# A change to a kernel

A Trainium2 kernel in raw Bass. Each change is traced through the code before it is run; then its result is given, and at the end why.

## The inputs

From the reference program:

~~~python
D_MODEL = 1024
BATCH = 1
SEQ = 256
DEPTH = 2
CHUNK = 64
LEFT_CHUNKS = 8
BAND = (LEFT_CHUNKS + 1) * CHUNK
HEAD_DIM = 64
N_HEADS_A = 8
N_HEADS_C = 8
WIDTH_A = N_HEADS_A * HEAD_DIM
WIDTH_C = N_HEADS_C * HEAD_DIM
POOL_WINDOWS = (2, 4, 8, 16)
N_POOL_GROUPS = 4
POOL_GROUP_DIM = 128
WIDTH_B = N_POOL_GROUPS * POOL_GROUP_DIM
REL_CLIP = 128
N_REL = 2 * REL_CLIP + 1
N_BRANCHES = 3
D_FF = 2816
Q_BLOCK = 128
N_MOD = 9
EPS = 1e-6
NEG_INF = -1e30
SPLIT_SIZES = (WIDTH_A, WIDTH_A, WIDTH_A, WIDTH_B, WIDTH_C, WIDTH_C, WIDTH_C, N_HEADS_C, N_BRANCHES * D_MODEL)
D_IN = sum(SPLIT_SIZES)
SPLIT_POINTS = tuple(int(p) for p in np.cumsum(SPLIT_SIZES)[:-1])
HEADS_PER_GROUP = 8
DILATION_GROUPS = ((128, 1), (512, 4), (2048, 16))
N_GROUPS = len(DILATION_GROUPS)
N_ATTN_HEADS = N_GROUPS * HEADS_PER_GROUP
QKV_WIDTH = N_ATTN_HEADS * HEAD_DIM
ATTN_OUT = HEADS_PER_GROUP * HEAD_DIM
CONV_WIDTH = D_MODEL
CONV_K = 3
NUM_BUCKETS = 32
MAX_DISTANCE = 2048
BLOCK = 128
def setup_inputs(seed=0):
    out = dict(first_inputs(seed))
    for name, value in second_inputs(seed + 1).items():
        if name != "x":
            out[name + "_2"] = value
    return out
def setup_inputs(seed=0):
    import zlib
    import numpy as np
    out = dict(_drawn_inputs(seed))
    spreads = {}
    factors = {'qk_gain': 7.405, 'pool_scale': 3.37}
    for name, (base, spread) in spreads.items():
        noise = np.random.default_rng([zlib.crc32(name.encode()), seed]).standard_normal(out[name].shape)
        drawn = base * np.exp(spread * noise) if base else spread * noise
        out[name] = __import__('jax').numpy.asarray(drawn.astype(out[name].dtype))
    for name, factor in factors.items():
        out[name] = (out[name] * factor).astype(out[name].dtype)
    return out
~~~

## The kernel

This version passes the check below. Parts that the changes do not touch are left out, as marked.

~~~python
from contextlib import ExitStack
import numpy as np
import concourse.bass as bass
from concourse import mybir
F32 = mybir.dt.float32
F32R = mybir.dt.float32r
ALU = mybir.AluOpType
ACT = mybir.ActivationFunctionType
AX_X = mybir.AxisListType.X
P = 128
D = 1024
S = 256
TT = S // P
DEPTH = 2
D_FF = 2816
HEAD = 64
# ... lines 17 to 27 left out
LAST = len(BLOCKS) - 1
PARTS = tuple(c // 256 for c in BLOCKS)
# ... lines 30 to 46 left out
G_A, WA, WC, WO_A = 20, 28, 30, 32
# ... lines 48 to 60 left out
WCONV, G_B, WATTN, WO_B = 22, 38, 42, 44
# ... lines 62 to 75 left out
QKG, POOLS, CONVW, CVEC, PARAMS = 0, 8, 16, 64, 80
ID, UPTO, ONES, CAUSAL, CONSTS = 0, 128, 256, 384, 640
class Signal:
    def __init__(self, sem, per, start=0):
        self.sem, self.start = sem, start
        self.base = [start + sum(per[k] for k in STAGES[:s]) for s in range(len(STAGES) + 1)]
    def at(self, s, k):
        return self.base[s] + k
def build(nc, t, out):
    ctx = ExitStack()
    with ctx:
        def sb(name, shape, dt=F32):
            return ctx.enter_context(nc.sbuf_tensor(name, shape, dt))
        def ps(name, shape):
            return ctx.enter_context(nc.psum_tensor(name, shape, F32))
        def signal(name, f=0, a=0, b=0, start=0):
            return Signal(ctx.enter_context(nc.semaphore(name)), {"f": f, "a": a, "b": b}, start)
# ... lines 93 to 98 left out
        raw = sb("raw", [P, RAW, 2048])
        w_both = sb("w_both", [P, SLOTS, 2, 2048], F32R)
        ada_sum = sb("ada_sum", [P, 512])
        y = sb("y", [P, 8, 2, S], F32R)
        scale_all = sb("scale_all", [P, D])
        shift_all = sb("shift_all", [P, D])
        gate_all = sb("gate_all", [P, D])
# ... lines 106 to 111 stand in the diff
        seed = sb("seed", [P, 512])
        c_act = sb("c_act", [P, 2, 8])
        squares = sb("squares", [P, TT, 2])
        var = sb("var", [P, TT])
        root = sb("root", [P, TT])
        rstd = sb("rstd", [P, TT])
        head_sq = sb("head_sq", [P, TT, 8])
# ... lines 119 to 132 stand in the diff
        y_high, y_low = y[:, :, 0, :], y[:, :, 1, :]
        f_high, f_low = f_both[:, :, 0, :], f_both[:, :, 1, :]
        ident = const[:, ID:ID + P]
        ones = const[:, ONES:ONES + P]
        upto = const[:, UPTO:UPTO + S]
        causal = const[:, CAUSAL:CAUSAL + S]
        flat = lambda a: a.rearrange("p a b -> p (a b)")
# ... lines 140 to 142 left out
        bank = [ps(f"bank{i}", [P, 512]) for i in range(4)]
        acc = ps("acc", [P, 2048])
        small, stat = bank[2], bank[3]
# ... lines 146 to 149 left out
        def tokens(tt):
            return slice(P * tt, P * tt + P)
# ... lines 152 to 179 left out
        for s, kind in enumerate(STAGES):
# ... lines 181 to 226 left out
        qk_ready = signal("qk_ready", 0, 8, 12)
        f_split = signal("f_split", 0, 2, 0)
# ... lines 229 to 234 stand in the diff
        copied_c = signal("copied_c", 0, 0, 4)
        conv_in = signal("conv_in", 0, 0, 4)
        conv_ready = signal("conv_ready", 0, 0, 4)
        conv_times = signal("conv_times", 0, 0, 4)
        conv_high = signal("conv_high", 0, 0, 4)
        conv_split = signal("conv_split", 0, 0, 4)
        heads = {"a": 16, "b": 8}
        scores_done = signal("scores_done", 0, 32, 16)
        logits_ready = signal("logits_ready", 0, 32, 16)
# ... lines 244 to 249 left out
        y_ready = signal("y_ready", 0, 16, 8)
# ... lines 251 to 255 left out
        const_landed = signal("const_landed")
        x_landed = signal("x_landed")
        table_landed = signal("table_landed")
# ... lines 259 to 280 left out
        block = ctx.enter_context(nc.Block())
# ... lines 282 to 329 left out
        for s, kind in enumerate(STAGES):
# ... lines 331 to 344 left out
        def _(sp):
# ... lines 346 to 371 left out
            def load_gain(s):
                sp.wait_ge(normed.sem, normed.at(s, 4))
                sp.dma_start(scale_all[:, :], t["gains"][s + 1, :].partition_broadcast(P)).then_inc(gain_landed.sem, 16)
# ... lines 375 to 395 left out
        def _(act):
# ... lines 397 to 511 left out
            def attention(s, copy_gate, gates_from):
                kind, l = STAGES[s], (s // 3) % 2
                wide, turns, count = {"a": P, "b": 3 * P}[kind], TURNS[kind], HEADS[kind]
                def bias_load(i):
                    src = table_groups[i // 4][i % 4] if kind == "b" else table_rows[l * 20 + i]
                    dst = bias_t[:, i % 2, :]
                    dst = dst.rearrange("p (g n) -> p g n", g=3) if kind == "b" else dst[:, 0:S]
                    act.dma_start(dst, src).then_inc(bias_landed[i % 2].sem, 16)
                def out_part(m):
                    act.wait_ge(out_done.sem, out_done.at(s, m + 1))
                    tile, r0 = m // 2, HEAD * (m % 2)
                    activate(y_high[r0:r0 + HEAD, tile, :], small[r0:r0 + HEAD, S:2 * S], ACT.Copy
                             ).then_inc(y_high_ready.sem, 1)
                act.wait_ge(table_stored.sem, 160 if kind == "b" else 80 * (l + 1))
                for i in range(2):
                    bias_load(i)
                for i in range(count + VALUE_STEP[kind]):
                    if kind == "b" and i >= VALUE_STEP[kind]:
                        out_part(i - VALUE_STEP[kind])
                    m = i - TURN_STEP[kind]
                    if 0 <= m < count:
                        o = 576 * (m % 2) if kind == "a" else 0
                        for part in range(turns):
                            n = turns * m + part
                            w = 3 * wide // turns
                            act.wait_ge(turned_done.sem, turned_done.at(s, n + 1))
                            activate(probs_t[:, o + w * part:o + w * part + w], turned[n % 2][:, 0:w], ACT.Copy
                                     ).then_inc(turned_ready.sem, 1)
                    if i < count:
                        for half, logits in enumerate(logit_places(kind, i)):
                            c = 2 * (i % 2) + half
                            act.wait_ge(logits_ready.sem, logits_ready.at(s, 2 * i + half + 1))
                            activate(logits, logits, ACT.Exp, bias=neg_top[:, c:c + 1], accum_out=total[:, c:c + 1]
                                     ).then_inc(exp_ready.sem, 1)
                        if i + 2 < 8:
                            bias_load(i + 2)
                    if kind == "a" and i >= VALUE_STEP[kind]:
                        out_part(i - VALUE_STEP[kind])
                    if i % 4 == 3 and i < count:
                        copy_gate(i // 4, 0)
                    if i % 2 == 0 and 0 < i <= count:
                        if i % 4 == 0:
                            copy_gate(i // 4 - 1, 1)
                        high(s, gates_from + i // 2 - 1 + 4)
            def sigmoid(s, k):
                g = proj_f[:, 4096 + 2048 * k:6144 + 2048 * k]
                act.wait_ge(taken.sem, taken.at(s + 1, 0))
                activate(g, g, ACT.Sigmoid).then_inc(gates_ready.sem, 1)
# ... lines 560 to 567 left out
            def mixer_a(s):
# ... lines 569 to 584 left out
                def heads_out(i, tt):
# ... lines 586 to 588 left out
                    activate(proj[:, 4 * i:4 * i + 4, tokens(tt)], fours(bank[BANK_A[j] + tt][:, :]), ACT.Copy,
                             scale=params[:, gain:gain + 1]).then_inc(qk_ready.sem, 1)
# ... lines 591 to 605 left out
                act.dma_start(proj_f[:, 1536:2048].rearrange("p (g e) -> p g e", g=4),
                              t["w_pool"].rearrange("l g c e -> l c g e")[l]).then_inc(side_landed.sem, 16)
# ... lines 608 to 613 left out
                for k in range(4, G_A):
# ... lines 615 to 618 left out
                    if k == 6:
                        for g in range(4):
                            act.wait_ge(pool_y_done.sem, pool_y_done.at(s, 1))
                            activate(y_high[:, g, :], acc[:, 512 * g + S:512 * g + 2 * S], ACT.Copy,
                                     scale=params[:, POOLS + 4 * l + g:POOLS + 4 * l + g + 1]
                                     ).then_inc(pool_high.sem, 1)
                    if k in (8, 10, 14, 16):
                        i = (8, 10, 14, 16).index(k)
                        for tt in range(TT):
                            heads_out(i, tt)
                    if k in (7, 9, 13, 15):
                        i = (7, 9, 13, 15).index(k)
                        for tt in range(TT):
# ... lines 632 to 638 stand in the diff
                        j = k // 2
                        for tt in range(TT):
                            block_ready(j, tt)
# ... lines 642 to 651 stand in the diff
                attention(s, copy_gate, G_A)
                sigmoid(s, 0)
# ... lines 654 to 657 left out
            def mixer_b(s):
                def block_ready(j, tt):
                    if tt == 0:
                        act.wait_ge(part_done.sem, part_done.at(s, j + 1))
                    else:
                        wait_used(s, 2 * j + 1 if j < 5 else G_B + 2 * (j - 5) + 1)
# ... lines 664 to 680 left out
                for k in range(4, G_B):
# ... lines 682 to 684 left out
                    if 10 <= k < 18 and k % 2 == 0:
# ... lines 686 to 689 left out
                        activate(temp[:, 0:512], bank[(k - 10) % 4][:, :], ACT.Copy).then_inc(copied_c.sem, 1)
# ... lines 691 to 695 left out
                    if 26 <= k:
                        i = k - 26
                        wait_used(s, k)
                        activate(flat(proj[:, 2 * i:2 * i + 2, :]), bank[i % 4][:, :], ACT.Copy,
                                 scale=HEAD ** -0.5 if i < 6 else 1.0).then_inc(qk_ready.sem, 1)
# ... lines 701 to 715 left out
            act.dma_start(scale_all[:, :], t["gains"][0, :].partition_broadcast(P)).then_inc(gain_landed.sem, 16)
            for half, dst in enumerate(first_bias):
                act.dma_start(dst, t["bias_ada"][0:1, 1024 * half:1024 * half + 1024]).then_inc(rows_landed.sem, 16)
            act.dma_start(tok_f[0:16, P - 1:P - 1 + REL], t["rel_rows"]).then_inc(table_landed.sem, 16)
# ... lines 720 to 727 stand in the diff
            for i in range(4):
                g = params[:, QKG + 2 * i:QKG + 2 * i + 1]
                activate(g, g, ACT.Copy, scale=HEAD ** -0.5).then_inc(c_ready.sem, 1)
            for p in range(2):
                act.wait_ge(first_done.sem, p + 1)
                activate(shift_all[:, 512 * p:512 * p + 512], bank[p][:, :], ACT.Copy).then_inc(mod_ready.sem, 1)
# ... lines 734 to 751 left out
        def _(dve):
            tensor = nc.vector.tensor_tensor
            fused = nc.vector.scalar_tensor_tensor
            links = [0]
            def linked(ins):
                links[0] += 1
                ins.then_inc(chain.sem, 1)
                dve.wait_ge(chain.sem, links[0])
# ... lines 760 to 775 left out
            def sum_step(s, p, k):
# ... lines 777 to 785 left out
                fused(out=ada_sum[:, :], in0=src[:, 512 * (k % 4):512 * (k % 4) + 512], scalar=c_act[:, layer // 2, k:k + 1],
                      in1=ada_sum[:, :] if k else seed[:, :], op0=ALU.mult, op1=ALU.add).then_inc(ada_part.sem, 1)
# ... lines 788 to 801 left out
            def update(s, tt, half):
# ... lines 803 to 809 left out
                tensor(xx, xx, w, ALU.add).then_inc(x_ready.sem, 1)
            def norm(s, tt):
# ... lines 812 to 820 left out
                for half in range(2):
# ... lines 822 to 827 left out
                    else:
                        linked(scaled)
                        tensor(w, w, shift_all[:, c], ALU.add).then_inc(normed.sem, 1)
            def low_of_h(s, tt, half, merged=0):
                dve.wait_ge(h_high_ready.sem, h_high_ready.at(s, merged + 2 * tt + half + 1))
                dst = slice(4 * half, 4 * half + 4)
                tensor(h_low[:, dst, tokens(tt)], fours(bank[tt + 2 * half][:, :]),
                       h_high[:, dst, tokens(tt)].bitcast(F32), ALU.subtract).then_inc(h_ready.sem, 1)
# ... lines 836 to 863 left out
            def ffn(s):
# ... lines 865 to 873 left out
                def low_of_hidden(n, tt):
                    c = BLOCKS[n]
                    dst = slice(4 * (n % 2), 4 * (n % 2) + c // P)
                    dve.wait_ge(hidden_high.sem, hidden_high.at(s, 2 * n + tt + 1))
                    tensor(y_low[:, dst, tokens(tt)], fours(bank[2 + tt][:, 0:c]),
                           y_high[:, dst, tokens(tt)].bitcast(F32), ALU.subtract).then_inc(hidden_split.sem, 1)
# ... lines 880 to 898 left out
                        scale_ready(s, k)
                low_of_hidden(LAST, 0)
# ... lines 901 to 907 stand in the diff
                def out_part(m):
                    tile, r0 = m // 2, HEAD * (m % 2)
                    dve.wait_ge(y_high_ready.sem, y_high_ready.at(s, m + 1))
                    tensor(y_low[r0:r0 + HEAD, tile, :], small[r0:r0 + HEAD, S:2 * S],
                           y_high[r0:r0 + HEAD, tile, :].bitcast(F32), ALU.subtract).then_inc(y_ready.sem, 1)
                def logits(m):
# ... lines 914 to 920 left out
                    for half, (score, logit) in enumerate(zip(score_places(kind, m), logit_places(kind, m))):
                        c = 2 * (m % 2) + half
                        dve.wait_ge(scores_done.sem, scores_done.at(s, 2 * m + (half + 1 if kind == "b" else 2)))
                        if forget:
                            bias = causal[:, 128:256] if half == 0 else causal[:, 0:256]
                            linked(fused(out=logit, in0=score, scalar=cum_q[:, half, m - 8:m - 7], in1=bias,
                                         op0=ALU.add, op1=ALU.add))
                        else:
                            bias = grouped(bias_t[:, m % 2, 0:groups * S])
                            if half == 0:
                                bias = bias[:, :, 128:256]
# ... lines 932 to 934 left out
                def normalize(m):
                    for half, logit in enumerate(logit_places(kind, m)):
                        c = 2 * (m % 2) + half
                        dve.wait_ge(exp_ready.sem, exp_ready.at(s, 2 * m + half + 1))
                        linked(nc.vector.reciprocal(share[:, c:c + 1], total[:, c:c + 1]))
                        nc.vector.tensor_scalar(logit, logit, share[:, c:c + 1], None, ALU.mult
                                                ).then_inc(probs_ready.sem, 1)
                for i in range(count + values):
                    if kind == "b" and i >= values:
                        out_part(i - values)
                    if i < count:
# ... lines 946 to 953 stand in the diff
                        low(s, gates_from + (i - 1) // 2 + 3)
                    if kind == "a" and SUM_HEAD <= i < SUM_HEAD + 8:
# ... lines 956 to 958 left out
            def merge(s, tt, half, group, last_unit, gates, first=False, last=False):
                acc_wait(s, 3 * group, last_unit, tt, half)
                w, g = half_of(work, tt, half), gate_at(gates, tt, half)
                if first:
                    tensor(w, acc_at(tt, half), g, ALU.mult).then_inc(acc_taken.sem, 1)
                    return
                part = temp[:, 512 * half:512 * half + 512]
                tensor(part, acc_at(tt, half), g, ALU.mult).then_inc(acc_taken.sem, 1)
                taken_before = 4 * group + 2 * tt + half
                dve.wait_ge(acc_taken.sem, acc_taken.at(s, taken_before + 1))
                add = tensor(w, w, part, ALU.add)
                if last:
                    add.then_inc(normed.sem, 1)
            def mixer_a(s):
                l = (s // 3) % 2
                def heads_in(i):
                    j = QK_A[i]
                    for tt in range(TT):
                        dve.wait_ge(head_squared.sem, head_squared.at(s, 2 * i + tt + 1))
                        nc.vector.tensor_reduce(head_sq[:, tt, :],
                                                temp[:, 512 * tt:512 * tt + 512].rearrange("p (h e) -> p h e", e=HEAD),
                                                AX_X, ALU.add).then_inc(head_summed.sem, 1)
                    for tt in range(TT):
                        dve.wait_ge(head_rooted.sem, head_rooted.at(s, 2 * i + tt + 1))
                        linked(nc.vector.reciprocal(head_rstd[:, tt, :], head_root[:, tt, :]))
                        tensor(hidden_at(tt, 512).rearrange("p (h e) -> p h e", e=HEAD),
# ... lines 985 to 996 stand in the diff
                    low(s, k + 4)
                for k in range(4, G_A):
                    if k == 5:
                        for g in range(4):
                            dve.wait_ge(pool_d_done.sem, pool_d_done.at(s, 1))
                            nc.vector.tensor_copy(proj[:, 8 + g, :], acc[:, 512 * g:512 * g + S]
                                                  ).then_inc(pool_d_ready.sem, 1)
                    if k == 6:
                        for g in range(4):
                            dve.wait_ge(pool_high.sem, pool_high.at(s, g + 1))
                            fused(out=y_low[:, g, :], in0=acc[:, 512 * g + S:512 * g + 2 * S],
# ... lines 1008 to 1013 stand in the diff
                        dve.wait_ge(taken.sem, taken.at(s, TAKEN_A.index((2, 1)) + 1))
# ... lines 1015 to 1034 stand in the diff
                        merge(s, tt, half, 1, WA + 1, 0)
                scale_ready(s, 29)
                low(s, WO_A)
                dve.wait_ge(gates_ready.sem, gates_ready.at(s, 2))
                for half in range(2):
                    merge(s, 0, half, 2, WC + 1, 1, last=True)
# ... lines 1041 to 1050 left out
            def mixer_b(s):
                l = (s // 3) % 2
                def conv(i):
# ... lines 1054 to 1056 left out
                    for tap in range(3):
                        for a in range(2):
                            d = 2 * i + a
                            dst = temp[:, S * a:S * a + S]
# ... lines 1061 to 1072 left out
                    tensor(temp[:, 512:1024], temp[:, 0:512], bank[i][:, :], ALU.mult).then_inc(conv_times.sem, 1)
                    dve.wait_ge(conv_high.sem, conv_high.at(s, i + 1))
                    tensor(y_low[:, 2 * i:2 * i + 2, :], pairs(temp[:, 512:1024]),
                           y_high[:, 2 * i:2 * i + 2, :].bitcast(F32), ALU.subtract).then_inc(conv_split.sem, 1)
# ... lines 1077 to 1082 left out
                for k in range(4, G_B):
                    if 10 <= k < 18 and k % 2:
# ... lines 1085 to 1087 left out
                        tensor(conv_u()[:, 2 * i:2 * i + 2, 2:2 + S], pairs(temp[:, 0:512]),
                               pairs(bank[(k - 10) % 4][:, :]), ALU.mult).then_inc(conv_in.sem, 1)
                    if 18 <= k < 22:
                        conv(k - 18)
                    if k == WCONV + 3:
                        dve.wait_ge(taken.sem, taken.at(s, TAKEN_B.index((1, 1)) + 1))
                        for tt in range(TT):
                            for half in range(2):
# ... lines 1096 to 1102 stand in the diff
                low(s, WO_B + 2)
                for half in range(2):
                    low_of_h(s, 0, half, 4)
                for half in range(2):
                    merge(s, 1, half, 1, WATTN + 1, 1, last=True)
# ... lines 1108 to 1111 left out
            def first_sum(p, n):
                dve.wait_ge(first_landed[p].sem, 16)
                w = place8(first_places[p])
                nc.vector.tensor_scalar(w[:, 0, :], w[:, 0, :], c_act[:, 0, 0:1], None, ALU.mult
                                        ).then_inc(first_part.sem, 1)
                for k in range(1, 8):
# ... lines 1118 to 1123 stand in the diff
            nc.vector.tensor_copy(probs_t[:, 0:1024].rearrange("p (k n) -> p k n", k=8),
                                  c_act[:, 0, :].unsqueeze(2).to_broadcast([P, 8, P])).then_inc(c_spread.sem, 1)
            first_sum(0, 0)
            dve.wait_ge(table_landed.sem, 80)
            nc.vector.tensor_copy(tok_f[0:16, 0:P - 1], tok_f[0:16, P - 1:P].to_broadcast([16, P - 1])
# ... lines 1129 to 1147 left out
        def _(pe):
            mm = nc.tensor.matmul
            def triple(dst, a_h, a_l, b_h, b_l, start):
                mm(dst, a_h, b_h, start=start, stop=False, skip_group_check=True)
                mm(dst, a_h, b_l, start=False, stop=False, skip_group_check=True)
                return mm(dst, a_l, b_h, start=False, stop=True, skip_group_check=True)
# ... lines 1154 to 1157 left out
            def block_unit(s, k, tt, dst, part=0, parts=2, fresh=False, first=0, end=None):
# ... lines 1159 to 1168 left out
                if tt == 1:
                    last.then_inc(used.sem, 1)
                elif part == parts - 1:
                    last.then_inc(part_done.sem, 1)
            def channel_unit(s, k, dst):
# ... lines 1174 to 1179 left out
                last.then_inc(used.sem, 1)
# ... lines 1181 to 1197 left out
            def turn_h(s, tt, half, merged=0):
# ... lines 1199 to 1202 left out
                last.then_inc(h_turned.sem, 1)
# ... lines 1204 to 1216 left out
            def ffn(s):
# ... lines 1218 to 1227 left out
                def turn_hidden(n, tt):
# ... lines 1229 to 1232 left out
                    last.then_inc(hidden_turned.sem, 1)
# ... lines 1234 to 1277 left out
                down(LAST - 1, 1, 1)
                down(LAST, 0, 1)
# ... lines 1280 to 1286 stand in the diff
                def scores(m):
                    forget = m >= 8
                    h_no = m % 8
                    rows_ = slice(HEAD * (h_no % 2), HEAD * (h_no % 2) + HEAD)
                    if m >= (1 if kind == "b" else 2):
                        pe.wait_ge(logits_ready.sem, logits_ready.at(s, 2 * (m if kind == "b" else m - 1)))
                    for half, dst in enumerate(score_places(kind, m)):
                        w = P * (1 + half)
                        for g in range(groups):
                            qt, kt = (4 * g, 12 + 4 * g) if kind == "b" else ((8, 12) if forget else (0, 4))
                            last = mm(dst[:, w * g:w * g + w], proj[rows_, qt + h_no // 2, P * half:P * half + P],
# ... lines 1298 to 1304 stand in the diff
                    o = 576 * (m % 2) if kind == "a" else 0
                    for part in range(turns):
# ... lines 1307 to 1311 left out
                        for j, g3 in enumerate((part,) if kind == "b" else (0, 1, 2)):
                            for g in range(groups):
                                c = o + (P * g if g3 == 0 else wide + S * g + P * (g3 - 1))
                                d = wide * j + P * g
                                last = nc.tensor.transpose(turned[n % 2][:, d:d + P], temp[:, c:c + P], ident)
                        last.then_inc(turned_done.sem, 1)
                def values(m):
                    o = 576 * (m % 2) if kind == "a" else 0
                    if m:
                        pe.wait_ge(y_ready.sem, y_ready.at(s, m))
                    pe.wait_ge(turned_ready.sem, turned_ready.at(s, turns * (m + 1)))
                    base = 1024 if m >= 8 else 0
                    for half in range(2):
                        parts = [(0, 0)] if half == 0 else [(0, 1), (1, 2)]
                        todo = [(g, kt, g3) for kt, g3 in parts for g in range(groups)]
                        for j, (g, kt, g3) in enumerate(todo):
                            c = (512 * g if kind == "b" else base) + P * (m % 8 // 2)
                            p0 = o + wide * g3 + P * g
                            last = mm(small[:, S + P * half:S + P * half + P], tok[:, kt, c:c + P],
                                      probs_t[:, p0:p0 + P], start=j == 0, stop=j == len(todo) - 1,
                                      skip_group_check=True)
                    last.then_inc(out_done.sem, 1)
# ... lines 1334 to 1345 stand in the diff
                        turn(i - 1)
                    if i < count:
                        gate_unit(i // 4, i // 2 % 2, i % 2)
            def last_rows(s, first):
                for half in range(2):
                    turn_h(s, 0, half, 4)
                for tt in range(TT):
# ... lines 1353 to 1363 left out
            def mixer_a(s):
                def block(j, part, tt, fresh=False, first_row=0, end=None):
                    if part == 0 and j in (6, 7, 8, 9):
                        pe.wait_ge(qk_ready.sem, qk_ready.at(s, 2 * (j - 6) + tt + 1))
                    elif part == 0 and j >= 2:
                        before = {2: 0, 3: 1, 4: 2}.get(j, j - 1)
                        pe.wait_ge(taken.sem, taken.at(s, TAKEN_A.index((before, tt)) + 1))
                    block_unit(s, 2 * j + part, tt, bank[BANK_A[j] + tt][:, :], part, 2, fresh, first_row, end)
                def turn_heads(i):
                    j = QK_A[i]
                    for tt in range(TT):
                        pe.wait_ge(head_normed.sem, head_normed.at(s, 2 * i + tt + 1))
                        src = hidden_at(tt, 512)
                        for q in range(4):
# ... lines 1378 to 1393 stand in the diff
                block(1, 1, 0, False, 0, 2)
                turn_h(s, 1, 0)
                turn_h(s, 1, 1)
                block(1, 1, 0, False, 2)
                block(0, 0, 1, True)
                block(0, 1, 1, True)
                block(1, 0, 1)
                block(1, 1, 1)
                for k in range(4, G_A):
# ... lines 1403 to 1411 left out
                    if k == 5:
# ... lines 1413 to 1415 left out
                        for g in range(4):
                            mm(acc[:, 512 * g:512 * g + S], tok[:, 0, 512 + P * g:512 + P * g + P],
                               proj_f[:, 384 * g:384 * g + S], start=True, stop=False, skip_group_check=True)
                            last = mm(acc[:, 512 * g + P:512 * g + S], tok[:, 1, 512 + P * g:512 + P * g + P],
                                      proj_f[:, 384 * g + S:384 * g + S + P], start=False, stop=True,
                                      skip_group_check=True)
                        last.then_inc(pool_d_done.sem, 1)
                    if k == 6:
                        for g in range(4):
                            pe.wait_ge(pool_d_ready.sem, pool_d_ready.at(s, g + 1))
                            last = mm(acc[:, 512 * g + S:512 * g + 2 * S], proj_f[:, 1536 + P * g:1536 + P * g + P],
                                      proj[:, 8 + g, :], start=True, stop=True, skip_group_check=True)
                        last.then_inc(pool_y_done.sem, 1)
                    if k in (8, 10, 14, 16):
                        turn_heads((8, 10, 14, 16).index(k))
                    if k == 8:
# ... lines 1432 to 1450 stand in the diff
                    for i in range(2):
                        row_unit(s, WA + i, tt, y, (2 * i, 2 * i + 1), start=i == 0, last=i == 1)
                ada(s, 29)
                for tt in range(TT):
                    for i in range(2):
                        row_unit(s, WC + i, tt, y, (4 + 2 * i, 5 + 2 * i), start=i == 0, last=i == 1,
# ... lines 1457 to 1459 left out
            def mixer_b(s):
                def block(j, part, tt, fresh=False, first_row=0, end=None):
                    if part == 0 and j in (2, 3, 4, 6):
                        before = {2: 0, 3: 1, 4: 2, 6: 5}[j]
                        pe.wait_ge(taken.sem, taken.at(s, TAKEN_B.index((before, tt)) + 1))
                    first = 2 * j if j < 5 else G_B + 2 * (j - 5)
                    block_unit(s, first + part, tt, bank[BANK_B[j] + tt][:, :], part, 2, fresh, first_row, end)
# ... lines 1467 to 1477 left out
                for k in range(4, G_B):
# ... lines 1479 to 1502 left out
                    if k == 28:
                        pe.wait_ge(acc_taken.sem, acc_taken.at(s, 4))
# ... lines 1505 to 1511 stand in the diff
                        row_unit(s, WATTN + i, tt, y, (2 * i, 2 * i + 1), start=i == 0, last=i == 1)
                last_rows(s, WO_B)
            pe.wait_ge(const_landed.sem, 16)
            pe.wait_ge(rows_landed.sem, 48)
            nc.tensor.transpose(acc[:, 0:PARAMS], tok_f[0:PARAMS, 2048:2048 + P], ident[0:PARAMS, 0:PARAMS]
                                ).then_inc(params_turned.sem, 1)
            pe.wait_ge(table_landed.sem, 80)
# ... lines 1519 to 1521 left out
            for p in range(4):
# ... lines 1523 to 1526 left out
                else:
                    pe.wait_ge(first_landed[p].sem, 16)
                    for k in range(8):
                        mm(bank[p][:, :], probs_t[:, P * k:P * k + P], w[:, k, :], start=k == 0, stop=False,
                           skip_group_check=True)
                mm(bank[p][:, :], ones[0:1, :], first_bias[p // 2][:, 512 * (p % 2):512 * (p % 2) + 512], start=False, stop=True,
                   skip_group_check=True).then_inc(first_done.sem, 1)
# ... lines 1534 to 1562 left out
def kernel(**inputs):
# ... lines 1564 to 1566 left out
    row = lambda *parts: np.concatenate([np.ascontiguousarray(p).reshape(-1, P) for p in parts])
    const, pool, one_hot, mask = constants()
    qk_gains = np.repeat(a["qk_gain"].reshape(8, 1, HEAD), 2, axis=1)
    arrays = {
        "x": a["x"],
        "w_ada_all": np.concatenate([a["w_ada"], a["ada_w_2"]]),
        "ffn_gate_all": np.concatenate([a["ffn_w_gate"], a["ffn_w_gate_2"]]),
# ... lines 1574 to 1580 stand in the diff
        "rows": row(qk_gains, a["pool_scale"], a["conv_w_2"], a["c"], a["c_2"]),
        "bias_ada": np.concatenate([a["b_ada"], a["ada_b_2"]]),
# ... lines 1583 to 1592 left out
~~~

## The check

Each version is built for the chip and then run in the instruction-level simulator with its race detector on. The run must end, and the outputs must be finite and agree with the reference within bounds. A version can fail by a data race, a semaphore race, a deadlock, NaN or inf, wrong values, a read of memory that it has not written, or a refusal by the build. The simulator fills memory that was never written with NaN and refuses most reads of bytes that still belong to an earlier tile.

## Change 1, to the kernel above

~~~diff
--- before.py
+++ after.py
@@ -106,6 +106,7 @@
         tok = sb("tok", [P, TT, 1536])
         temp = sb("temp", [P, 1152])
         probs_t = sb("probs_t", [P, 1152])
+        bias_at = -(-nc.sbuf_base // 32) * 32
         bias_t = sb("bias_t", [P, 2, 768])
         const = sb("const", [P, CONSTS])
         params = sb("params", [P, PARAMS])
@@ -119,14 +120,15 @@
         head_root = sb("head_root", [P, TT, 8])
         head_rstd = sb("head_rstd", [P, TT, 8])
         eps = sb("eps", [P, 1])
-        cum_k = bias_t[0:8, 0, 2 * S:3 * S]
+        cum_both = nc.alloc_sbuf_tensor_at("cum_both", [P, S], F32R, offset=bias_at + 4 * S)
         f_raw = bias_t[:, 1, 2 * S:2 * S + 64].rearrange("p (k n) -> p k n", k=8)
+        f_val = bias_t[0:8, 1, S:2 * S]
+        f_abs = bias_t[0:8, 1, 2 * S:3 * S]
+        logf = bias_t[:, 0, 2 * S:2 * S + P].rearrange("p (t n) -> p t n", t=TT)
+        cum_q = bias_t[:, 0, 2 * S + P:2 * S + P + 16].rearrange("p (t h) -> p t h", t=TT)
         f_both = sb("f_both", [P, 8, 2, 8], F32R)
-        f_bias = sb("f_bias", [P, DEPTH, 8])
-        f_val = bias_t[:, 1, 576:592].rearrange("p (t h) -> p t h", t=TT)
-        f_abs = bias_t[:, 1, 592:608].rearrange("p (t h) -> p t h", t=TT)
-        logf = bias_t[:, 1, 608:624].rearrange("p (t h) -> p t h", t=TT)
-        cum_q = bias_t[:, 1, 624:640].rearrange("p (t h) -> p t h", t=TT)
+        f_bias = sb("f_bias", [8, DEPTH])
+        pick = sb("pick", [64, 8], F32R)
         softmax = sb("softmax", [P, 3, 4])
         neg_top, total, share = softmax[:, 0, :], softmax[:, 1, :], softmax[:, 2, :]
         h_high, h_low = h[:, :, 0, :], h[:, :, 1, :]
@@ -229,6 +231,10 @@
         f_done = signal("f_done", 0, 1, 0)
         f_ready = signal("f_ready", 0, 1, 0)
         f_abs_ready = signal("f_abs_ready", 0, 1, 0)
+        logf_turned = signal("logf_turned", 0, 1, 0)
+        logf_ready = signal("logf_ready", 0, 1, 0)
+        cum_high = signal("cum_high", 0, 1, 0)
+        pick_ready = signal("pick_ready")
         step_act = signal("step_act", 0, 2, 0)
         cum_done = signal("cum_done", 0, 2, 0)
         cum_ready = signal("cum_ready", 0, 2, 0)
@@ -632,7 +638,7 @@
                             squares_of_heads(i, tt)
                         for tt in range(TT):
                             roots_of_heads(i, tt)
-                    if k == 12:
+                    if k == 11:
                         act.wait_ge(side_landed.sem, side_landed.at(s, 48))
                         activate(f_high, f_raw, ACT.Copy).then_inc(f_split.sem, 1)
                     if k in (17, 19):
@@ -642,10 +648,14 @@
                             evacuate(s, j, tt, None, tok[:, tt, 1024 * (j - 8):1024 * (j - 8) + 512])
                     high(s, k + 4)
                     modulate(s, k)
-                act.wait_ge(f_abs_ready.sem, f_abs_ready.at(s, 1))
-                activate(flat(f_abs[:, :, :]), flat(f_abs[:, :, :]), ACT.Exp, scale=-1.0).then_inc(step_act.sem, 1)
-                act.wait_ge(step_act.sem, step_act.at(s, 1))
-                activate(flat(f_abs[:, :, :]), flat(f_abs[:, :, :]), ACT.Ln, bias=1.0).then_inc(step_act.sem, 1)
+                    if k == 14:
+                        act.wait_ge(f_abs_ready.sem, f_abs_ready.at(s, 1))
+                        activate(f_abs, f_abs, ACT.Exp, scale=-1.0).then_inc(step_act.sem, 1)
+                        act.wait_ge(step_act.sem, step_act.at(s, 1))
+                        activate(f_abs, f_abs, ACT.Ln, bias=1.0).then_inc(step_act.sem, 1)
+                    if k == 18:
+                        act.wait_ge(cum_done.sem, cum_done.at(s, 2))
+                        activate(cum_both[0:40, :], acc[0:40, 0:S], ACT.Copy, scale=-1.0).then_inc(cum_high.sem, 1)
                 def copy_gate(q, tt):
                     block_ready(10 + q, tt)
                     evacuate(s, 10 + q, tt, None, gate_at(q // 2, tt, q % 2))
@@ -720,8 +730,7 @@
             act.dma_start(tok_f[0:32, TAB:TAB + 24], t["rel_bias_2"]).then_inc(table_landed.sem, 16)
             act.dma_start(tok_f[0:32, 2 * TAB:3 * TAB], t["one_hot"]).then_inc(table_landed.sem, 16)
             act.dma_start(tok_f[0:24, 3 * TAB:4 * TAB], t["distance_mask"]).then_inc(table_landed.sem, 16)
-            act.dma_start(flat(f_bias[:, :, :]), t["forget_bias"].rearrange("l h -> (l h)").partition_broadcast(P)
-                          ).then_inc(table_landed.sem, 16)
+            act.dma_start(f_bias[:, :], t["forget_bias"]).then_inc(table_landed.sem, 16)
             act.wait_ge(zeros_ready.sem, 2)
             act.wait_ge(params_ready.sem, 1)
             activate(flat(c_act[:, :, :]), params[:, CVEC:CVEC + 16], ACT.Silu).then_inc(c_ready.sem, 1)
@@ -901,7 +910,7 @@
                 low_of_hidden(LAST, 1)
                 scale_ready(s, DOWN[LAST - 1] + 1)
                 early(s)
-            def attention(s, gates_from, log_sums):
+            def attention(s, gates_from):
                 kind = STAGES[s]
                 groups, ago, count, values = {"a": 1, "b": GROUPS2}[kind], TURN_STEP[kind], HEADS[kind], VALUE_STEP[kind]
                 grouped = lambda a: a.rearrange("p (g n) -> p g n", g=groups)
@@ -946,8 +955,6 @@
                         logits(i)
                     if kind == "a" and 1 <= i <= count:
                         normalize(i - 1)
-                    if kind == "a" and i == 4:
-                        log_sums()
                     if kind == "a" and i >= values:
                         out_part(i - values)
                     if i % 2 and 3 <= i <= count + 1:
@@ -985,12 +992,6 @@
                                bank[BANK_A[j] + tt][:, :].rearrange("p (h e) -> p h e", e=HEAD),
                                head_rstd[:, tt, :].unsqueeze(2).to_broadcast([P, 8, HEAD]), ALU.mult
                                ).then_inc(head_normed.sem, 1)
-                def log_sums():
-                    dve.wait_ge(cum_done.sem, cum_done.at(s, 2))
-                    nc.vector.tensor_copy(flat(cum_q[:, :, :]), small[:, 32:48]).then_inc(cum_ready.sem, 1)
-                    nc.vector.tensor_scalar(cum_k, small[0:8, S:2 * S], -1.0, None, ALU.mult
-                                            ).then_inc(cum_ready.sem, 1)
-                    dve.wait_ge(cum_ready.sem, cum_ready.at(s, 2))
                 for half in range(2):
                     low_of_h(s, 1, half)
                 for k in range(4):
@@ -1008,6 +1009,28 @@
                                   scalar=params[:, POOLS + 4 * l + g:POOLS + 4 * l + g + 1],
                                   in1=y_high[:, g, :].bitcast(F32), op0=ALU.mult, op1=ALU.subtract
                                   ).then_inc(pool_ready.sem, 1)
+                    if k == 14:
+                        dve.wait_ge(f_done.sem, f_done.at(s, 1))
+                        linked(nc.vector.tensor_scalar(f_val, acc[0:8, 0:S], f_bias[:, l:l + 1], None, ALU.add))
+                        fused(out=f_abs, in0=f_val, scalar=-1.0, in1=f_val, op0=ALU.mult, op1=ALU.max
+                              ).then_inc(f_abs_ready.sem, 1)
+                        linked(nc.vector.memset(logf[:, :, :], 0.0))
+                    if k == 15:
+                        dve.wait_ge(step_act.sem, step_act.at(s, 2))
+                        fused(out=f_val, in0=f_val, scalar=0.0, in1=f_abs, op0=ALU.min, op1=ALU.subtract
+                              ).then_inc(f_ready.sem, 1)
+                    if k == 17:
+                        dve.wait_ge(logf_turned.sem, logf_turned.at(s, 1))
+                        turned_f = acc[:, S:S + 16].rearrange("p (t h) -> p t h", t=TT)
+                        nc.vector.tensor_copy(logf[:, :, 0:8], turned_f)
+                        nc.vector.tensor_copy(logf[:, :, 32:40], turned_f).then_inc(logf_ready.sem, 1)
+                    if k == 19:
+                        dve.wait_ge(cum_high.sem, cum_high.at(s, 1))
+                        nc.vector.tensor_copy(cum_q, acc[:, S + 32:S + 48].rearrange("p (t h) -> p t h", t=TT)
+                                              ).then_inc(cum_ready.sem, 1)
+                        fused(out=cum_both[32:40, :], in0=acc[32:40, 0:S], scalar=-1.0, in1=cum_both[32:40, :].bitcast(F32),
+                              op0=ALU.mult, op1=ALU.subtract).then_inc(cum_ready.sem, 1)
+                        dve.wait_ge(cum_ready.sem, cum_ready.at(s, 2))
                     if k in (7, 9, 13, 15):
                         heads_in((7, 9, 13, 15).index(k))
                     if k == 11:
@@ -1015,20 +1038,12 @@
                         for tt in range(TT):
                             for half in range(2):
                                 merge(s, tt, half, 0, WB + 1, 0, first=True)
-                    if k == 13:
+                    if k == 12:
                         dve.wait_ge(f_split.sem, f_split.at(s, 1))
                         tensor(f_low, f_raw, f_high.bitcast(F32), ALU.subtract).then_inc(f_split.sem, 1)
                     low(s, k + 4)
                     scale_ready(s, k)
-                dve.wait_ge(f_done.sem, f_done.at(s, 1))
-                linked(tensor(f_val[:, :, :], small[:, 16:32].rearrange("p (t h) -> p t h", t=TT),
-                              f_bias[:, l, :].unsqueeze(1).to_broadcast([P, TT, 8]), ALU.add))
-                fused(out=flat(f_abs[:, :, :]), in0=flat(f_val[:, :, :]), scalar=-1.0, in1=flat(f_val[:, :, :]),
-                      op0=ALU.mult, op1=ALU.max).then_inc(f_abs_ready.sem, 1)
-                dve.wait_ge(step_act.sem, step_act.at(s, 2))
-                fused(out=flat(logf[:, :, :]), in0=flat(f_val[:, :, :]), scalar=0.0, in1=flat(f_abs[:, :, :]),
-                      op0=ALU.min, op1=ALU.subtract).then_inc(f_ready.sem, 1)
-                attention(s, G_A, log_sums)
+                attention(s, G_A)
                 dve.wait_ge(gates_ready.sem, gates_ready.at(s, 1))
                 for tt in range(TT):
                     for half in range(2):
@@ -1096,7 +1111,7 @@
                                 merge(s, tt, half, 0, WCONV + 3, 1, first=True)
                     low(s, k + 4)
                     scale_ready(s, k)
-                attention(s, G_B, None)
+                attention(s, G_B)
                 dve.wait_ge(gates_ready.sem, gates_ready.at(s, 1))
                 for half in range(2):
                     merge(s, 0, half, 1, WATTN + 1, 1, last=True)
@@ -1118,6 +1133,8 @@
                     dve.wait_ge(first_part.sem, 8 * n + k)
                     fused(out=w[:, 0, :], in0=w[:, k, :], scalar=c_act[:, 0, k:k + 1], in1=w[:, 0, :],
                           op0=ALU.mult, op1=ALU.add).then_inc(first_part.sem, 1)
+            dve.wait_ge(const_landed.sem, 16)
+            tensor(pick[:, :], ident[0:64, 0:8], ident[0:64, 32:40], ALU.add).then_inc(pick_ready.sem, 1)
             dve.wait_ge(params_turned.sem, 1)
             nc.vector.tensor_copy(params[:, :], acc[:, 0:PARAMS]).then_inc(params_ready.sem, 1)
             dve.wait_ge(c_ready.sem, 1)
@@ -1280,7 +1297,7 @@
                 down(LAST, 1, 1, (0,))
                 turn_next(s)
                 down(LAST, 1, 1, (1,))
-            def attention(s, gate_unit, log_sums):
+            def attention(s, gate_unit):
                 kind = STAGES[s]
                 groups, turns, count, ago = {"a": 1, "b": GROUPS2}[kind], TURNS[kind], HEADS[kind], VALUE_STEP[kind]
                 wide = P * groups
@@ -1298,7 +1315,7 @@
                                       proj[rows_, kt + h_no // 2, 0:w], start=True, stop=not forget,
                                       skip_group_check=True)
                         if forget:
-                            last = mm(dst[:, 0:w], ident[0:8, h_no:h_no + 1].to_broadcast([8, P]), cum_k[:, 0:w],
+                            last = mm(dst[:, 0:w], pick[0:40, h_no:h_no + 1].to_broadcast([40, P]), cum_both[0:40, 0:w],
                                       start=False, stop=True, skip_group_check=True)
                         last.then_inc(scores_done.sem, 1)
                 def turn(m):
@@ -1334,12 +1351,8 @@
                 for i in range(count + ago):
                     if kind == "a" and 2 <= i < count + 2:
                         turn(i - 2)
-                    if kind == "a" and i == 4:
-                        log_sums()
                     if i < count:
                         scores(i)
-                    if kind == "a" and i == 4:
-                        pe.wait_ge(cum_ready.sem, cum_ready.at(s, 2))
                     if i >= ago:
                         values(i - ago)
                     if kind == "b" and 1 <= i <= count:
@@ -1378,16 +1391,6 @@
                             last = nc.tensor.transpose(bank[BANK_A[j] + tt][:, P * q:P * q + P],
                                                        src[:, P * q:P * q + P], ident)
                         last.then_inc(head_turned.sem, 1)
-                def log_sums():
-                    pe.wait_ge(f_ready.sem, f_ready.at(s, 1))
-                    pe.wait_ge(y_ready.sem, y_ready.at(s, 1))
-                    mm(small[:, 32:40], upto[:, 0:P], logf[:, 0, :], start=True, stop=True, skip_group_check=True)
-                    mm(small[:, 40:48], upto[:, P:S], logf[:, 0, :], start=True, stop=False, skip_group_check=True)
-                    mm(small[:, 40:48], upto[:, 0:P], logf[:, 1, :], start=False, stop=True, skip_group_check=True
-                       ).then_inc(cum_done.sem, 1)
-                    mm(small[0:8, S:2 * S], logf[:, 0, :], upto, start=True, stop=False, skip_group_check=True)
-                    mm(small[0:8, S + P:2 * S], logf[:, 1, :], upto[:, 0:P], start=False, stop=True,
-                       skip_group_check=True).then_inc(cum_done.sem, 1)
                 block(0, 0, 0, True)
                 block(0, 1, 0, True)
                 block(1, 0, 0)
@@ -1432,19 +1435,37 @@
                         pe.wait_ge(pool_ready.sem, pool_ready.at(s, 4))
                     if k == 12:
                         pe.wait_ge(acc_taken.sem, acc_taken.at(s, 4))
+                    if k == 13:
+                        pe.wait_ge(f_split.sem, f_split.at(s, 2))
+                        for tile in range(8):
+                            last = triple(acc[0:8, 0:S], f_high[:, tile, :], f_low[:, tile, :],
+                                          h_high[:, tile, :], h_low[:, tile, :], tile == 0)
+                        last.then_inc(f_done.sem, 1)
+                    if k == 16:
+                        pe.wait_ge(f_ready.sem, f_ready.at(s, 1))
+                        for tt in range(TT):
+                            last = nc.tensor.transpose(acc[:, S + 8 * tt:S + 8 * tt + 8], f_val[:, tokens(tt)],
+                                                       ident[0:8, 0:8])
+                        last.then_inc(logf_turned.sem, 1)
+                    if k == 18:
+                        pe.wait_ge(logf_ready.sem, logf_ready.at(s, 1))
+                        mm(acc[:, S + 32:S + 40], upto[:, 0:P], logf[:, 0, 0:8], start=True, stop=True,
+                           skip_group_check=True)
+                        mm(acc[:, S + 40:S + 48], upto[:, P:S], logf[:, 0, 0:8], start=True, stop=False,
+                           skip_group_check=True)
+                        mm(acc[:, S + 40:S + 48], upto[:, 0:P], logf[:, 1, 0:8], start=False, stop=True,
+                           skip_group_check=True).then_inc(cum_done.sem, 1)
+                        mm(acc[0:40, 0:S], logf[:, 0, 0:40], upto, start=True, stop=False, skip_group_check=True)
+                        mm(acc[0:40, P:S], logf[:, 1, 0:40], upto[:, 0:P], start=False, stop=True,
+                           skip_group_check=True).then_inc(cum_done.sem, 1)
                     ada(s, k)
-                pe.wait_ge(f_split.sem, f_split.at(s, 2))
                 pe.wait_ge(taken.sem, taken.at(s, TAKEN_A.index((8, 1)) + 1))
-                for tt in range(TT):
-                    for tile in range(8):
-                        last = triple(small[:, 16 + 8 * tt:24 + 8 * tt], h_high[:, tile, tokens(tt)],
-                                      h_low[:, tile, tokens(tt)], f_high[:, tile, :], f_low[:, tile, :],
-                                      tt == 0 and tile == 0)
-                last.then_inc(f_done.sem, 1)
+                pe.wait_ge(cum_ready.sem, cum_ready.at(s, 2))
+                pe.wait_ge(pick_ready.sem, 1)
                 pe.wait_ge(qk_ready.sem, qk_ready.at(s, 8))
                 pe.wait_ge(taken.sem, taken.at(s, TAKEN_A.index((9, 1)) + 1))
                 mod_wait(s, 5)
-                attention(s, lambda q, part, tt: block(10 + q, part, tt), log_sums)
+                attention(s, lambda q, part, tt: block(10 + q, part, tt))
                 pe.wait_ge(y_ready.sem, y_ready.at(s, 16))
                 mod_wait(s, 5)
                 for tt in range(TT):
@@ -1505,7 +1526,7 @@
                     ada(s, k)
                 pe.wait_ge(qk_ready.sem, qk_ready.at(s, 12))
                 mod_wait(s, 6)
-                attention(s, lambda q, part, tt: block(5 + q, part, tt), None)
+                attention(s, lambda q, part, tt: block(5 + q, part, tt))
                 pe.wait_ge(y_ready.sem, y_ready.at(s, 8))
                 for tt in range(TT):
                     for i in range(2):
@@ -1574,7 +1595,7 @@
         "ffn_up_all": np.concatenate([a["ffn_w_up"], a["ffn_w_up_2"]]),
         "ffn_down_all": np.concatenate([a["ffn_w_down"], a["ffn_w_down_2"]]),
         "w_in": a["w_in"], "w_in_2": a["w_in_2"], "w_branch": a["w_branch"], "w_out": a["w_out"],
-        "w_pool": a["w_pool"], "forget_bias": a["forget_bias"],
+        "w_pool": a["w_pool"], "forget_bias": a["forget_bias"].T.copy(),
         "rel_bias_2": a["rel_bias_2"].reshape(32, 3, 2, 4).transpose(0, 2, 1, 3).reshape(32, 24).copy(),
         "w_conv_out_2": a["w_conv_out_2"], "w_attn_out_2": a["w_attn_out_2"], "w_o_2": a["w_o_2"],
         "rel_rows": np.ascontiguousarray(a["rel_bias"].reshape(16, REL)[:, ::-1]),
~~~

### Trace

1. Hunks in order.
 - SBUF: `bias_at` is taken before `bias_t`. `cum_both` [128,256] F32R is placed at `bias_at + 4 * S`. `f_val`, `f_abs`, `logf` and `cum_q` are re-cut from `bias_t`. `f_bias` becomes [8,2], and `pick` [64,8] F32R is new.
 - Signals: `logf_turned`, `logf_ready`, `cum_high` (one per a stage) and `pick_ready`.
 - ACT: `f_high` moves from k 12 to 11, Exp/Ln go to k 14, the `cum_both` copy to k 18, and the `f_bias` DMA becomes plain.
 - DVE: `log_sums` is removed, work is added at k 14, 15, 17 and 19, `f_low` moves from 13 to 12, and `pick` is built at start-up.
 - PE: the forget matmul uses `pick` and `cum_both`; `log_sums` is removed; f matmuls go to k 13, transposes to 16, sums to 18, all in `acc[:, 0:512]`. `cum_ready` and `pick_ready` are waited on before attention.
 - Host: `forget_bias` is transposed.

2. Layout of `bias_t` [128,2,768], row 6144 bytes. `cum_both` starts 1024 bytes in and is 1024 bytes long: slot 0, columns 256:512. `logf` is slot 0, 512:640 (2×64), and `cum_q` is 640:656. In slot 1, `f_val` is 256:512, `f_abs` 512:768, `f_raw` 512:576. Only `f_abs` and `f_raw` overlap. Does a bias DMA hit these? For kind a, `dst[:, 0:S]` writes columns 0:256 only, so no. The placement holds if the allocator puts `bias_t` at `sbuf_base` rounded up to 32; the allocator's rounding and whether it tolerates overlap are not printed. This stays a small residual.

3. Is `f_raw` still being read when `f_abs` is written? ACT reads it for `f_high` (f_split 1), DVE for `f_low` (f_split 2). PE waits `f_split.at(s, 2)`, then increments `f_done`; DVE waits that before writing `f_abs`. Closed.

4. Stage reuse: stage b loads all 768 columns. Its bias is read by DVE `logits` after landing. PE's reads of `cum_both` end before `scores_done`, on which DVE, ACT and y depend before ACT issues b's loads. No new unordered pair appears in the printed lines.

5. `f_bias`: the host gives [8,2], matching `f_bias[:, :]`. The column `f_bias[:, l:l+1]` is one value per head on partitions 0:8, the same partitions as `acc[0:8, 0:S]`. The DMA is still one increment of 16, so `table_landed` still totals five DMAs, 80, and DVE waits 80 at start-up. Closed.

6. k 13 on PE: `triple(acc[0:8, 0:S], f_high, f_low, h_high, h_low, tile == 0)` computes (W^T h) of shape [8,256], K=128, M=8, N=256, half a bank. Only tile 0 starts, and tiles 1 to 7 accumulate with nothing else between. All of `h` is already split, since both token halves served blocks 0 and 1. The earlier tenant of `acc`, the merge at DVE k 11, is covered by PE's `acc_taken.at(s, 4)` at k 12.

7. k 14: DVE waits `f_done`, writes `f_val` linked, then `f_abs`, then a linked memset of `logf`. ACT waits `f_abs_ready`, then Exp, waits `step_act` 1, then Ln with increment 2. k 15: DVE waits 2 and writes min(f,0) − log(1+exp(−|f|)), the right log-sigmoid, incrementing `f_ready`. Every handoff has a wait.

8. k 16: PE waits `f_ready` and transposes [8,128] twice into `acc[:, 256:264]` and `264:272` with `ident[0:8, 0:8]`. DVE's read of the bank ended before `f_ready`. At k 17 DVE copies to `logf[:, :, 0:8]` and `32:40`; only the second copy signals. Could PE see the first unfinished? The Trainium skill says the Vector queue is strict FIFO and a following op, unless it is not held, starts after the pipe empties. Both copies read PSUM at partition 0 and write SBUF at partition 0, so the second need not be held, and the skill warns about same-engine visibility. The second copy's completion, though, comes after the first's on an in-order streaming datapath, and one intervening op sufficed in the skill's measurement. `merge` leans on the same order: a non-last `add` has no increment, and a later product's `acc_taken` is what precedes the next read of `w`. A slight doubt remains.

9. k 18: three matmuls give `acc[:, 288:304]`; the second of the t=1 pair accumulates before any later start. Then `acc[0:40, 0:S]` starts and `acc[0:40, P:S]` accumulates. The Trainium skill says a start clears written bits over the bank's touched quadrants; the 288:304 group is already finished, data stay, and the last matmul finds its columns set. Output rows 8 to 31 come from memset zeros, rows 32 to 39 repeat rows 0 to 7. `cum_done` gets its two increments.

10. ACT waits `cum_done` 2 and writes the rounded −cum into `cum_both[0:40]`. DVE at k 19 waits `cum_high`, copies `cum_q`, and replaces rows 32:40 by −cum − high. Thus the two readers of bank 0 do not overlap, and start partition 32 agrees across operands. DVE waits `cum_ready` 2 before logits use `cum_q`; PE waits it before any scores can reuse `acc`. ACT's rows 0:31 reach PE through `cum_high` and then `cum_ready`.

11. Forget matmul: `pick` row r, column h is 1 for r = h or r = 32 + h, so K=40 sums high and low of head h, and rows 8 to 31 contribute zero. Result −cum_k, as before. Widths 128 and 256 match `w`. Both operands are F32R, written as F32R by ACT and DVE. `pick` is built after DVE waits `const_landed`, and PE waits `pick_ready`. Closed.

12. Is there a cycle? The waits run ACT 11 → DVE 12 → PE 13 → DVE 14 → ACT 14 (tail) → DVE 15 → PE 16 → DVE 17 → PE 18 → ACT 18 (tail) → DVE 19. Each points to the same or an earlier k. Within k 14, ACT issues `high(s, 18)` before waiting `f_abs_ready`, and DVE produces that signal before `low(s, 18)`. In k 18, ACT waits after `high(s, 22)`, while DVE needs `cum_high` only at 19. `heads_in` at 15 already needed ACT past 14. No cycle is visible.

13. Removed waits: PE's `y_ready` 1 guarded the old writes to `small`; `values` keeps its own `y_ready.at(s, m)`. The old `taken` (8,1), (9,1) and `mod_wait` remain. Nothing reads `small[:, 16:48]` any longer in the printed lines.

14. Does `ada(s, k)` use columns 0:512 of `acc`? The old wait on `acc_taken` at k 12 suggests that `ada` writes somewhere in `acc` soon after, and `modulate` reads it. Its bank is in left-out lines; sharing bank 0 would collide with steps 7 to 10. No printed line decides this.

15. Forecast: the riskiest new access is ACT and DVE reading bank 0 of `acc` amid the loop; among printed lines, `cum_done`, `cum_high` and `cum_ready` close it. Residual doubts are `ada`'s bank, the aliased allocation, and the unsignalled first `logf` copy. No printed line yields a fault, so a pass is expected.

Verdict before the run: it passes the check (chance of passing: 73 in 100).

### Result

The version failed with a data race.

~~~text
PsumBankConflict: PSUM bank conflict (core 0): PE WRITE(acc) and the earlier PE WRITE(acc) both use PSUM bank 5, partitions 0-31, and nothing orders them: the earlier instruction is PE instruction #1677 and engine PE is only synchronized with PE instructions through #1658. PSUM collision: two Tensor Engine matmuls from different row tiles (stationary operands at SBUF partitions 64 and 0, tiling mode 64x128) write the same PSUM bank quadrant (partitions 0-127 and 0-127) without ordering. The PE array runs different row tiles of one tiling mode concurrently; on trn2 this is NRT error 1004 (PSUM_COLLISION) at 4 or more fp32 columns per matmul and silently wrong sums at 1-2 columns.
Prior Instruction I-11270 :  PE Matmult wait:S[logits_ready]>=16 out=[dt.float32@acc_set+512:[[2048, 128], [1, 128]]] in=[dt.float32@proj_set+527360:[[8192, 64], [1, 128]], dt.float32@proj_set+526336:[[8192, 64], [1, 128]]] start_tensor_calc=True stop_tensor_calc=False tile_size=(64, 128) tile_position=(64, 0) 
Current Instruction I-11271 :  PE Matmult out=[dt.float32@acc_set+512:[[2048, 128], [1, 128]]] in=[dt.float32r@cum_both_50_set:[[256, 40], [1, 128]], dt.float32r@pick_set+1:[[8, 40], [0, 128]]] start_tensor_calc=False stop_tensor_calc=True tile_size=(64, 128) tile_position=(0, 0)  update:S[scores_done]++1
~~~

## Trying a fix

No step of the trace found this. The current instruction I-11271 is the forget matmul with `pick[0:40, ...]` and `cum_both[0:40, ...]`: tile (64, 128) at (0, 0). The earlier I-11270 is the score matmul of m = 9, waiting for 2 * (9 - 1) = 16: odd `h_no` puts `rows_` at 64:128, tile (64, 128) at (64, 0). Both write the same bank. The old bias used 8 rows, a smaller tiling mode; the change's K = 40 made the modes equal, so every odd forget head has two row tiles in one bank. A repair must give both matmuls one row tile. A wait between them would also order them; a second copy of `pick` and of the sums at partitions 64:104 keeps the packed matmul and needs only queue order. Both halves share this line.

~~~diff
--- before.py
+++ after.py
@@ -125,9 +125,9 @@
         f_val = bias_t[0:8, 1, S:2 * S]
         f_abs = bias_t[0:8, 1, 2 * S:3 * S]
-        logf = bias_t[:, 0, 2 * S:2 * S + P].rearrange("p (t n) -> p t n", t=TT)
-        cum_q = bias_t[:, 0, 2 * S + P:2 * S + P + 16].rearrange("p (t h) -> p t h", t=TT)
+        logf = bias_t[:, 0, 2 * S:3 * S].rearrange("p (t n) -> p t n", t=TT)
+        cum_q = bias_t[:, 1, 2 * S + P:2 * S + P + 16].rearrange("p (t h) -> p t h", t=TT)
         f_both = sb("f_both", [P, 8, 2, 8], F32R)
         f_bias = sb("f_bias", [8, DEPTH])
-        pick = sb("pick", [64, 8], F32R)
+        pick = sb("pick", [P, 8], F32R)
         softmax = sb("softmax", [P, 3, 4])
         neg_top, total, share = softmax[:, 0, :], softmax[:, 1, :], softmax[:, 2, :]
@@ -238,5 +238,5 @@
         step_act = signal("step_act", 0, 2, 0)
         cum_done = signal("cum_done", 0, 2, 0)
-        cum_ready = signal("cum_ready", 0, 2, 0)
+        cum_ready = signal("cum_ready", 0, 3, 0)
         copied_c = signal("copied_c", 0, 0, 4)
         conv_in = signal("conv_in", 0, 0, 4)
@@ -656,5 +656,5 @@
                     if k == 18:
                         act.wait_ge(cum_done.sem, cum_done.at(s, 2))
-                        activate(cum_both[0:40, :], acc[0:40, 0:S], ACT.Copy, scale=-1.0).then_inc(cum_high.sem, 1)
+                        activate(cum_both[0:104, :], acc[0:104, 0:S], ACT.Copy, scale=-1.0).then_inc(cum_high.sem, 1)
                 def copy_gate(q, tt):
                     block_ready(10 + q, tt)
@@ -1023,13 +1023,16 @@
                         dve.wait_ge(logf_turned.sem, logf_turned.at(s, 1))
                         turned_f = acc[:, S:S + 16].rearrange("p (t h) -> p t h", t=TT)
-                        nc.vector.tensor_copy(logf[:, :, 0:8], turned_f)
-                        nc.vector.tensor_copy(logf[:, :, 32:40], turned_f).then_inc(logf_ready.sem, 1)
+                        for c in (0, 32, 64, 96):
+                            copied = nc.vector.tensor_copy(logf[:, :, c:c + 8], turned_f)
+                        copied.then_inc(logf_ready.sem, 1)
                     if k == 19:
                         dve.wait_ge(cum_high.sem, cum_high.at(s, 1))
                         nc.vector.tensor_copy(cum_q, acc[:, S + 32:S + 48].rearrange("p (t h) -> p t h", t=TT)
                                               ).then_inc(cum_ready.sem, 1)
-                        fused(out=cum_both[32:40, :], in0=acc[32:40, 0:S], scalar=-1.0, in1=cum_both[32:40, :].bitcast(F32),
-                              op0=ALU.mult, op1=ALU.subtract).then_inc(cum_ready.sem, 1)
-                        dve.wait_ge(cum_ready.sem, cum_ready.at(s, 2))
+                        for r in (32, 96):
+                            fused(out=cum_both[r:r + 8, :], in0=acc[r:r + 8, 0:S], scalar=-1.0,
+                                  in1=cum_both[r:r + 8, :].bitcast(F32),
+                                  op0=ALU.mult, op1=ALU.subtract).then_inc(cum_ready.sem, 1)
+                        dve.wait_ge(cum_ready.sem, cum_ready.at(s, 3))
                     if k in (7, 9, 13, 15):
                         heads_in((7, 9, 13, 15).index(k))
@@ -1135,5 +1138,7 @@
                           op0=ALU.mult, op1=ALU.add).then_inc(first_part.sem, 1)
             dve.wait_ge(const_landed.sem, 16)
-            tensor(pick[:, :], ident[0:64, 0:8], ident[0:64, 32:40], ALU.add).then_inc(pick_ready.sem, 1)
+            for r in (0, HEAD):
+                tensor(pick[r:r + HEAD, :], ident[r:r + HEAD, r:r + 8], ident[r:r + HEAD, r + 32:r + 40], ALU.add
+                       ).then_inc(pick_ready.sem, 1)
             dve.wait_ge(params_turned.sem, 1)
             nc.vector.tensor_copy(params[:, :], acc[:, 0:PARAMS]).then_inc(params_ready.sem, 1)
@@ -1316,5 +1321,6 @@
                                       skip_group_check=True)
                         if forget:
-                            last = mm(dst[:, 0:w], pick[0:40, h_no:h_no + 1].to_broadcast([40, P]), cum_both[0:40, 0:w],
+                            r = HEAD * (h_no % 2)
+                            last = mm(dst[:, 0:w], pick[r:r + 40, h_no:h_no + 1].to_broadcast([40, P]), cum_both[r:r + 40, 0:w],
                                       start=False, stop=True, skip_group_check=True)
                         last.then_inc(scores_done.sem, 1)
@@ -1456,11 +1462,11 @@
                         mm(acc[:, S + 40:S + 48], upto[:, 0:P], logf[:, 1, 0:8], start=False, stop=True,
                            skip_group_check=True).then_inc(cum_done.sem, 1)
-                        mm(acc[0:40, 0:S], logf[:, 0, 0:40], upto, start=True, stop=False, skip_group_check=True)
-                        mm(acc[0:40, P:S], logf[:, 1, 0:40], upto[:, 0:P], start=False, stop=True,
+                        mm(acc[0:104, 0:S], logf[:, 0, 0:104], upto, start=True, stop=False, skip_group_check=True)
+                        mm(acc[0:104, P:S], logf[:, 1, 0:104], upto[:, 0:P], start=False, stop=True,
                            skip_group_check=True).then_inc(cum_done.sem, 1)
                     ada(s, k)
                 pe.wait_ge(taken.sem, taken.at(s, TAKEN_A.index((8, 1)) + 1))
-                pe.wait_ge(cum_ready.sem, cum_ready.at(s, 2))
-                pe.wait_ge(pick_ready.sem, 1)
+                pe.wait_ge(cum_ready.sem, cum_ready.at(s, 3))
+                pe.wait_ge(pick_ready.sem, 2)
                 pe.wait_ge(qk_ready.sem, qk_ready.at(s, 8))
                 pe.wait_ge(taken.sem, taken.at(s, TAKEN_A.index((9, 1)) + 1))
~~~

For odd heads both matmuls now start at partition 64, for even heads at 0, so each pair shares one row tile. Zeros fill the spare rows of `cum_both`, and the sums keep their values. `logf` grows to 256 columns, so `cum_q` moves to slot 1, columns 640:656, where `f_abs` is finished and `f_raw` does not reach. `cum_ready` counts 3 and `pick_ready` 2. Left-out users of `bias_t`, or a later fault in the unfinished run, are the main risks. Chance of passing: 80 in 100.

The patched version passed the check.

The pass confirms that one row tile for each score and forget pair cures the collision; it was not run on a chip. The sentence that a repair "must give both matmuls one row tile" is too strong, since a wait on the first matmul's completion would do as well. The whole patch was tested as one, so the moved `cum_q`, the count of 3 and the three unsignalled `logf` copies are not proven alone. Nothing of the change is given up: `logf` and `pick` only grow, and no wait is added between the two matmuls. The "smaller tiling mode" of the old 8 rows is likely, not printed.

## Why change 1 failed

The deciding rule is in the message and in the Trainium skill's PSUM page: row tiles of one tiling mode may not write one bank × quadrant together. That page reports error 1004 at four or more fp32 columns. Here there are 128, so a chip would be harmed as well. `start=False` asks for accumulation and does not order row tiles. Before the change, the eight rows of `ident[0:8, ...]` and `cum_k` likely meant a 32-row tile, another mode, which the message's rule does not cover.

The trace in hindsight. Step 11 went wrong. It checked rows 0 to 39, widths and dtypes, said "K=40 sums high and low of head h" and ended "Closed". It never compared the start partition of `pick[0:40, ...]` with that of `proj[rows_, ...]`, and so passed over the order of two accumulating matmuls on one queue.

The printed `rows_ = slice(HEAD * (h_no % 2), HEAD * (h_no % 2) + HEAD)` and the shared `dst` were enough. With the PSUM page's row-tile rule and a row count grown past one 32-row strip, the collision could be worked out before the run.

Step 15 ranked the two readers of bank 0 of `acc` as riskiest; the fault was two PE writers in bank 5, and the printed `scores` lines show it, so its "No printed line yields a fault" was false. The unsignalled first `logf` copy was a doubt only: the patched version has three such copies and passed. The doubts about `ada` and the aliased allocation raised no message in either run.

To carry over. When a change alters the rows or the start partition of a matmul that writes a bank which another matmul also writes, compare the start partitions and row-tile sizes of the two in every case, here for every head parity. Two matmuls of equal tile size at different row starts may collide if they write one bank and quadrant with no wait between them, whether or not they accumulate. Queue order does not prevent it.
